# A change to a kernel

A Trainium2 kernel in raw Bass. Each change is traced through the code before it is run; then its result is given, and at the end why.

## The inputs

From the reference program:

~~~python
D_MODEL = 1024
BATCH = 1
SEQ = 512
DEPTH = 4
N_MIXERS = 3
EXPAND = 2
D_INNER = EXPAND * D_MODEL
POOL_WINDOWS = (2, 4, 8, 16)
N_POOL_GROUPS = len(POOL_WINDOWS)
POOL_GROUP = D_INNER // N_POOL_GROUPS
CONV_WIDTH = 3
N_HEADS = 16
QK_NOPE_DIM = 128
QK_ROPE_DIM = 64
V_HEAD_DIM = D_INNER // N_HEADS
Q_LORA_RANK = 384
KV_LORA_RANK = 256
MLA_IN_DIM = Q_LORA_RANK + KV_LORA_RANK + QK_ROPE_DIM + D_INNER
ATTN_SCALE = (QK_NOPE_DIM + QK_ROPE_DIM) ** -0.5
ROPE_BASE = 10000.0
Q_BLOCK = 128
NORM_EPS = 1e-6
MAX_POS_OFFSET = 1024
N_POOL = (DEPTH + 2) // 3
N_CONV = (DEPTH + 1) // 3
N_MLA = DEPTH // 3
DEPTH_2 = 2
CHUNK = 64
EPS = 1e-6
ROPE_THETA = 10000.0
SB_HEAD_DIM = 64
SB_WIDTH = D_MODEL // 2
SB_HEADS = SB_WIDTH // SB_HEAD_DIM
DF_HEAD_DIM = 64
DF_WIDTH = D_MODEL - SB_WIDTH
DF_HEADS = DF_WIDTH // (2 * DF_HEAD_DIM)
MIX_WIDTH = SB_WIDTH + DF_WIDTH
PROJ_WIDTH = 3 * SB_WIDTH + 3 * DF_WIDTH
D_FF = 4 * D_MODEL
_drawn_inputs = setup_inputs
def setup_inputs(seed=0):
    out = dict(first_inputs(seed))
    for name, value in second_inputs(seed + 1).items():
        if name != "x":
            out[name + "_2"] = value
    return out
def setup_inputs(seed=0):
    import zlib
    import numpy as np
    out = dict(_drawn_inputs(seed))
    spreads = {}
    factors = {'pool_scale': 3.173,
     'mla_norm': 8.0,
     'mla_q_norm': 8.0,
     'mla_kv_norm': 8.0,
     'attn_norm_2': 4.046,
     'subln_norm_2': 7.638,
     'lam_q2_2': 8.0,
     'mlp_norm_2': 3.677,
     'final_norm_2': 2.827}
    for name, (base, spread) in spreads.items():
        noise = np.random.default_rng([zlib.crc32(name.encode()), seed]).standard_normal(out[name].shape)
        drawn = base * np.exp(spread * noise) if base else spread * noise
        out[name] = __import__('jax').numpy.asarray(drawn.astype(out[name].dtype))
    for name, factor in factors.items():
        out[name] = (out[name] * factor).astype(out[name].dtype)
    return out
~~~

## The kernel

This version passes the check below. Parts that the changes do not touch are left out, as marked.

~~~python
import itertools
import math
from contextlib import ExitStack
import numpy as np
import concourse.bass as bass
from concourse import mybir
F32 = mybir.dt.float32
F32R = mybir.dt.float32r
I32 = mybir.dt.int32
ALU = mybir.AluOpType
ACT = mybir.ActivationFunctionType
AXX = mybir.AxisListType.X
S = 512
# ... lines 14 to 62 left out
CONV_BLOCKS = (2, 3, 4, 5, 6, 8, 9, 10, 11, 12, 13, 14)
# ... lines 64 to 89 left out
        self.do = handle
        self.sems = sems
        self.past = {}
    def wait_ge(self, name, value):
        if value > self.past.get(name, 0):
            self.past[name] = value
            self.do.wait_ge(self.sems[name], value)
# ... lines 97 to 102 left out
    def mark(self, name, *results, by=1):
        self.total[name] += by
        for r in results:
            assert r not in self.value or r[0] in ("accfree", "wfree", "stored"), r
            self.value[r] = (name, self.total[name])
        return self.sems[name], by
    def at(self, *result):
        if self.known is None:
            return "act", 0
        return self.known[result]
def unit_table(D):
# ... lines 114 to 134 left out
    for i2 in range(8):
        for i in (2 * i2, 2 * i2 + 1):
            if i in CONV_BLOCKS:
# ... lines 138 to 145 left out
            for off, nm in ((16, "cc"), (32, "ch"), (0, "cb"), (48, "cz")):
# ... lines 147 to 197 left out
        for at, now in flips:
# ... lines 199 to 204 left out
def temp_table():
# ... lines 206 to 228 left out
    for i2 in range(8):
        for i in (2 * i2, 2 * i2 + 1):
# ... lines 231 to 233 left out
            add(("cz", i))
# ... lines 235 to 269 left out
def program(nc, D, out):
    ctx = ExitStack()
    with ctx:
# ... lines 273 to 285 left out
        def over(name, cols, at, dt=F32):
# ... lines 287 to 302 left out
        R = sb("r", S)
# ... lines 304 to 317 left out
        conv_first = {unit["cp", i, 0]: i for i in CONV_BLOCKS}
# ... lines 319 to 331 left out
        def temp(*key):
            n = temps[key][0]
            return TF[n][:, PAD:PAD + S]
# ... lines 335 to 359 left out
        CV = (S1[:, 0:S], S1[:, S:2 * S])
        CB = (S2[:, 0:S], S2[:, S:2 * S])
# ... lines 362 to 387 left out
        def pe_program(handle, c):
# ... lines 389 to 552 left out
            def conv_layer():
                for i2 in range(8):
                    for i in (2 * i2, 2 * i2 + 1):
                        if i in CONV_BLOCKS:
# ... lines 557 to 564 left out
                        xgemm(1, "cb", i)
                        xgemm(1, "cz", i)
# ... lines 567 to 1052 left out
        def act_program(handle, c):
# ... lines 1054 to 1093 left out
            def root(use, n, log=False):
# ... lines 1095 to 1105 left out
                if log:
                    dst = own_temp(act, at, "rs", *use[1:])
                    act.wait_ge(*at("root", use))
                    act.do.activation(dst, t, ACT.Exp, scale=-0.5).then_inc(
                        *mark("act", ("rstd", use), ("tfree",) + rt_key(use)))
# ... lines 1111 to 1169 left out
            def conv_layer(done):
                def tap(i):
                    act.wait_ge(*at("ch", i))
                    if i > 1:
                        act.wait_ge(*at("cb", i - 2))
                    act.do.activation(CV[i % 2], temp("ch", i), ACT.Copy, scale=vcol("conv_w2", i)).then_inc(
                        *mark("act", ("cv2", i)))
                def gate(i):
                    t = temp("cz", i)
                    act.wait_ge(*at("czr", i))
                    act.do.activation(t, t, ACT.Silu).then_inc(*mark("act", ("czs", i)))
                def y_out(i):
                    y_high("co", i // 8, i % 8, temp("cz", i), ("czy", i))
# ... lines 1183 to 1193 left out
                def first_sum(i):
                    act.wait_ge(*at("czy", i - 2))
                    act.wait_ge(*at("mm", "c", i, "Q1"))
                    act.do.activation(CB[i % 2][:, 0:256], ps("cA", i)[:, 0:256], ACT.Copy).then_inc(
                        *mark("act", ("ca1", i)))
                def second_sums(i):
                    act.wait_ge(*at("mm", "c", i, "Q6"))
                    act.do.activation(CB[i % 2][:, 256:512], ps("cA", i)[:, 0:256], ACT.Copy).then_inc(
                        *mark("act", ("ca2", i)))
                    t = own_temp(act, at, "cz", i)
                    act.do.activation(t[:, 256:512], ps("cB", i)[:, 256:512], ACT.Copy).then_inc(
                        *mark("act", ("cc1", i)))
                def seven(i):
                    late = i - 1 in CONV_BLOCKS
# ... lines 1208 to 1221 left out
                def eight(i):
                    late = i - 1 in CONV_BLOCKS
# ... lines 1224 to 1239 left out
                    taking("cb", i)
# ... lines 1241 to 1244 left out
                    taking("cz", i)
# ... lines 1246 to 1250 left out
                for i2 in range(8):
                    for i in (2 * i2, 2 * i2 + 1):
                        if i in CONV_BLOCKS:
# ... lines 1254 to 1411 left out
            def second_layer(l):
# ... lines 1413 to 1419 left out
                def norms():
                    if l:
# ... lines 1422 to 1426 left out
                        act.do.activation(R[:, :], ps("rb")[:, :], ACT.Copy).then_inc(
                            *mark("act", ("rstd", 6), ("psfree", "rb")))
# ... lines 1429 to 1765 left out
        def dve_program(handle, c):
# ... lines 1767 to 1798 left out
            def recip_root(use, dst):
# ... lines 1800 to 1803 left out
                dve.do.reciprocal(dst, temp(*rt_key(use))).then_inc(
                    *mark("dve", ("rstd", use), ("tfree",) + rt_key(use)))
# ... lines 1806 to 1808 left out
            def scaled(dst, st, key, *done):
                dve.wait_ge(*at("mm", *key))
                dve.wait_ge(*at("rstd", st))
                dve.do.tensor_tensor(dst, ps(*key)[:, :], R[:, :], ALU.mult).then_inc(
# ... lines 1813 to 1825 left out
                    if st is not None and st != "mid" and st < 8:
                        x_low(st, m)
                    if st == "mid":
                        low_scaled(XL[m][:, :], x[m][:, :], XH[m][:, :], vcol("attn_norm0", m), ("xh", 4, m),
                                   ("xl", 4, m))
            def load():
                weights(0)
                dve.wait_ge(*at("vec"))
                for m in range(8):
                    x_low(0, m)
                    if m == 1:
                        weights(1)
                weights(2)
                dve.wait_ge(*at("const"))
                dve.do.tensor_copy(identr[:, :], ident)
                dve.do.tensor_copy(onesr[:, :], ones)
                dve.do.tensor_copy(trir[:, :], m_after)
                dve.do.tensor_scalar(hidden[:, :], m_before, 1.0, -NEG, ALU.subtract, ALU.mult).then_inc(
                    *mark("dve", ("ones",)))
            def pool_layer(j, st, out_st):
                sc_name = f"pool_scale{j}"
                for g in range(4):
                    w = 2 ** (g + 1)
                    for i in range(4):
                        taking("u", j, g, i)
                        if g == 0 and i == 0:
                            weights(unit["u", j, 0, 0] + 5)
                        if g == 0 and i == 0:
                            recip_root(st, R[:, :])
                        key = (j, g, i)
                        U = own_temp(dve, at, "U", *key)
                        scaled(U, st, ("u",) + key)
                        dve.wait_ge(*at("pads"))
                        src, names = ("U",) + key, ("B1", "B2")
                        for d in range(g + 1):
                            dst = (names[d % 2],) + key
                            o = own_temp(dve, at, *dst)
                            dve.wait_ge(*mine())
                            dve.do.tensor_tensor(o, temp(*src), shifted(src, 2 ** d), ALU.add).then_inc(*mark("dve"))
                            src = dst
                            if d == 0:
                                weights(unit["u", j, g, i] + AHEAD[i if g == 0 else 4])
                        other = own_temp(dve, at, names[(g + 1) % 2], *key)
                        s = temp(*src)
                        dve.wait_ge(*mine())
                        dve.do.scalar_tensor_tensor(other, s, 1.0 / w, U, ALU.mult, ALU.subtract).then_inc(*mark("dve"))
                        dve.wait_ge(*mine())
                        dve.do.tensor_tensor(other[:, 0:w], s[:, 0:w], const[:, C_CNT + 16 * g:C_CNT + 16 * g + w],
                                             ALU.mult).then_inc(*mark("dve"))
                        dve.wait_ge(*mine())
                        dve.do.tensor_tensor(other[:, 0:w], other[:, 0:w], U[:, 0:w], ALU.subtract).then_inc(
                            *mark("dve", ("pooled",) + key, ("tfree", "U") + key))
                        k = (g % 2) * 8 + i
                        low(G[k + 4][:, :], other, G[k][:, :], ("gh",) + key, ("gl",) + key, ("tfree", "B1") + key,
                            ("tfree", "B2") + key)
                    for i in range(4):
                        taking("z", j, g, i)
                        scaled(PZ[i], st, ("z", j, g, i), ("zr", j, g, i))
                        weights(unit["z", j, g, i] + 3)
                    for i2 in range(2):
                        taking("grp", j, g, i2)
                        for i in (2 * i2, 2 * i2 + 1):
                            key = (j, g, i)
                            t = own_temp(dve, at, "gy", *key)
                            dve.wait_ge(*at("mm", "grp", *key))
                            dve.wait_ge(*at("zs", *key))
                            dve.do.scalar_tensor_tensor(t, ps("grp", *key)[:, :], vcol(sc_name, 4 * g + i), PZ[i],
                                                        ALU.mult, ALU.mult).then_inc(
                                *mark("dve", ("gy",) + key, ("psfree", "grp") + key))
                            yi = (g % 2) * 4 + i
                            low(YL[yi][:, :], t, YH[yi][:, :], ("yh", f"po{j}", g // 2, yi),
                                ("yl", f"po{j}", g // 2, yi), ("tfree", "gy") + key)
                    if g % 2:
                        out_proj(f"po{j}", g // 2, out_st if g == 3 else None)
            def conv_layer():
                def taps(i):
                    a = CV[i % 2]
                    dve.wait_ge(*at("cv2", i))
                    dve.do.scalar_tensor_tensor(a, shifted(("ch", i), 1), vcol("conv_w1", i), a, ALU.mult,
                                                ALU.add).then_inc(*mark("dve"))
# ... lines 1906 to 1922 stand in the diff
                    dve.wait_ge(*at("xg", k))
                    dve.do.tensor_tensor(t1, y[:, 0:256], y[:, 256:512], ALU.subtract).then_inc(
                        *mark("dve", ("tc1", k)))
                    dve.do.tensor_tensor(t3, y4[:, 256:512], y[:, 256:512], ALU.subtract)
                    dve.wait_ge(*at("tc1", k))
                    dve.do.scalar_tensor_tensor(t2, t1, -1.0, y4[:, 256:512], ALU.mult, ALU.subtract).then_inc(
                        *mark("dve", ("tc2", k)))
                    dve.wait_ge(*at("tc2", k))
                    dve.do.scalar_tensor_tensor(t4, t2, -1.0, y4[:, 0:256], ALU.mult, ALU.subtract).then_inc(
                        *mark("dve", ("tcs", k)))
                def t_low(k):
                    low(TC[k][:, 1024:2048], TX[k % 2][:, :], TC[k][:, 0:1024], ("tch", k), ("tcl", k))
                def w_sum(i):
                    dve.wait_ge(*at("raw", unit["cp", i, 0]))
                    dve.wait_ge(*at("wS1", i))
                    if i - 2 in CONV_BLOCKS:
                        dve.wait_ge(*at("wS4", i - 2))
                    dve.do.tensor_tensor(conv_sum(i, "S2"), conv_sum(i, "S1"), raw[slots[unit["cp", i, 0]][0]][:, 0:512],
                                         ALU.add).then_inc(*mark("dve", ("ws", i, 0)))
                def third_sum(i):
                    t = temp("cz", i)
                    dve.wait_ge(*at("mm", "c", i, "Q7"))
                    dve.wait_ge(*at("cc1", i))
                    dve.do.tensor_tensor(t[:, 256:512], ps("cA", i)[:, 0:256], t[:, 256:512], ALU.add).then_inc(
                        *mark("dve", ("ca3", i)))
                def upper(i):
                    o = CB[i % 2]
                    dve.wait_ge(*at("mm", "c", i, "Q3"))
                    dve.wait_ge(*at("ca2", i))
                    dve.do.tensor_tensor(o, ps("cB", i)[:, :], o, ALU.add).then_inc(
                        *mark("dve", ("cup", i), ("psfree", "cB", i)))
                def lower(i):
                    t = temp("cz", i)
                    dve.wait_ge(*at("ca3", i))
                    dve.do.scalar_tensor_tensor(t[:, 256:512], t[:, 256:512], -1.0, R[:, 256:512], ALU.mult, ALU.mult)
                    dve.wait_ge(*at("mm", "c", i, "Q4"))
                    dve.do.scalar_tensor_tensor(t[:, 0:256], ps("cA", i)[:, 0:256], -1.0, R[:, 0:256], ALU.mult,
                                                ALU.mult).then_inc(*mark("dve", ("czr", i), ("psfree", "cA", i)))
                def gated(i):
                    o = CB[i % 2]
                    dve.wait_ge(*at("cup", i))
                    dve.wait_ge(*at("cv", i))
                    dve.do.tensor_tensor(o, o, CV[i % 2], ALU.mult).then_inc(*mark("dve", ("cb", i)))
                def joined(i):
                    dve.wait_ge(*at("mm", "cc", i))
                    dve.wait_ge(*at("r2"))
                    dve.do.tensor_tensor(CD, ps("cc", i)[:, :], CR2, ALU.mult).then_inc(*mark("dve", ("psfree", "cc", i)))
                def product(i):
                    t = own_temp(dve, at, "ch", i)
                    dve.wait_ge(*at("mm", "ch", i))
                    dve.wait_ge(*at("psfree", "cc", i))
                    dve.do.tensor_tensor(t, ps("ch", i)[:, :], CD, ALU.mult).then_inc(
                        *mark("dve", ("ch", i), ("psfree", "ch", i)))
                def seven(i):
                    late = i - 1 in CONV_BLOCKS
                    if late:
                        product(i - 1)
                        lower(i - 1)
                    weights(unit["cp", i, 0] + LOOK)
                    if late:
                        taps(i - 1)
# ... lines 1984 to 1990 stand in the diff
                    third_sum(i)
                    upper(i)
                    if i + 1 in CONV_BLOCKS:
                        w_sum(i + 1)
                    if late:
                        y_out(i - 1)
                    taking("ch", i)
                    weights(unit["cp", i, 3] + LOOK)
                def eight(i):
                    late = i - 1 in CONV_BLOCKS
                    if late:
                        product(i - 1)
                        lower(i - 1)
                    taking("cc", i)
                    if i == 0:
                        recip_root(1, R[:, :])
                        dve.wait_ge(*mine())
                        dve.do.tensor_tensor(CR2, R[:, :], R[:, :], ALU.mult).then_inc(*mark("dve", ("r2",)))
# ... lines 2009 to 2015 stand in the diff
                    joined(i)
                    taking("ch", i)
                    product(i)
                    taps(i)
                    if late:
                        y_out(i - 1)
                    if i == 1:
                        t_low(2)
                        t_sums(3)
                    taking("cb", i)
                    dve.wait_ge(*at("mm", "cb", i))
                    dve.wait_ge(*at("cv", i))
                    if i > 1:
                        dve.wait_ge(*at("czy", i - 2))
                    dve.do.tensor_tensor(CB[i % 2], ps("cb", i)[:, :], CV[i % 2], ALU.mult).then_inc(
                        *mark("dve", ("cb", i), ("psfree", "cb", i)))
                    if i == 0:
                        t_sums(0)
                    if i == 1:
                        t_low(3)
                    if i == 1:
                        w_sum(2)
                    taking("cz", i)
                    t = own_temp(dve, at, "cz", i)
                    scaled(t, 1, ("cz", i), ("czr", i))
# ... lines 2041 to 2047 stand in the diff
                        if i in CONV_BLOCKS:
                            seven(i)
                        else:
                            eight(i)
                    if i2 == 3:
                        out_proj("co", 0, between={1: positions, 2: lambda: angle("sin", SIN[:, :], 0.0, 0.0),
                                                   4: lambda: angle("cos", COS[:, :], 0.25, math.pi / 2),
                                                   6: lambda: w_sum(8)})
                    if i2 == 7:
                        out_proj("co", 1, 2)
            def turn_cos(key, src, need, *done):
                t1 = own_temp(dve, at, "t1", *key)
                for n in need:
                    dve.wait_ge(*at(*n))
                dve.do.tensor_tensor(t1, src, COS[:, :], ALU.mult).then_inc(*mark("dve", ("ta",) + key, *done))
            def turn_low(dst, high_, key):
                for kbs, k0, n in TP:
                    k = key + (kbs[0],)
                    low(dst[:, k0:k0 + n], ps("tp", *k)[:, 0:n], high_[:, k0:k0 + n], ("pth",) + k, ("ptl",) + k,
                        ("psfree", "tp") + k)
            def maxima(blocks, needs, mask, scale, base, done):
                for i, src in enumerate(blocks):
                    dve.wait_ge(*at(*needs[i]))
                    n = src.shape[1]
                    dve.do.tensor_tensor(src[:, n - 128:n], src[:, n - 128:n], mask, ALU.add).then_inc(
                        *mark("dve", ("masked",) + done + (i,)))
                for i, src in enumerate(blocks):
                    dve.wait_ge(*at("masked", *done, i))
                    dve.do.tensor_reduce(sc(base, i), src, AXX, ALU.max).then_inc(*mark("dve"))
                k = len(blocks)
                dve.wait_ge(*mine())
                dve.do.tensor_scalar(sc(base, 4, k), sc(base, 0, k), -scale, None, ALU.mult).then_inc(
                    *mark("dve", ("neg",) + done))
            def positions():
                dve.wait_ge(*at("pos"))
                dve.do.tensor_copy(OB[:, :], POS.bitcast(I32)).then_inc(*mark("dve"))
                dve.wait_ge(*mine())
                dve.do.tensor_scalar(OB[:, :], OB[:, :], const[:, C_INV:C_INV + 1], None, ALU.mult).then_inc(*mark("dve"))
            def angle(nm, r, turn, back):
                dve.wait_ge(*mine())
                dve.do.tensor_scalar(TURNS, OB[:, :], 1.0 / TWO_PI, turn, ALU.mult, ALU.add).then_inc(*mark("dve"))
                dve.wait_ge(*mine())
                dve.do.tensor_scalar(TURNS, TURNS, MAGIC, None, ALU.add).then_inc(*mark("dve"))
                dve.wait_ge(*mine())
                dve.do.tensor_scalar(TURNS, TURNS, MAGIC, None, ALU.subtract).then_inc(*mark("dve"))
                for src, step in ((OB[:, :], C1), (r, C2), (r, C3)):
                    dve.wait_ge(*mine())
                    dve.do.scalar_tensor_tensor(r, TURNS, -step, src, ALU.mult, ALU.add).then_inc(*mark("dve"))
                if back:
                    dve.wait_ge(*mine())
                    dve.do.tensor_scalar(r, r, back, None, ALU.add).then_inc(*mark("dve"))
                dve.wait_ge(*mine())
                dve.do.tensor_scalar(r, r, PI_LO, -PI_LO, ALU.min, ALU.max).then_inc(*mark("dve", ("angle", nm)))
            def mla_layer():
                def latent(nm, n, H, L, src):
                    r = temp("rt", nm)
                    dve.wait_ge(*at("root", nm))
                    dve.do.reciprocal(r, r).then_inc(*mark("dve", ("rstd", nm)))
                    for k in range(n):
                        dve.wait_ge(*at("rstd", nm))
                        dve.do.tensor_tensor(src[k], src[k], r, ALU.mult).then_inc(
                            *mark("dve", ("ln", nm, k), *([("tfree", "rt", nm)] if k == n - 1 else [])))
                        if k:
                            latent_low(nm, k - 1, H, L, src)
                    latent_low(nm, n - 1, H, L, src)
                def latent_low(nm, k, H, L, src):
                    low_scaled(L[k][:, :], src[k], H[k][:, :], vcol(f"{nm}_norm", k), ("lh", nm, k), ("ll", nm, k))
                def rope_low(h):
                    t = temp("t1", "m", h)
                    dve.wait_ge(*at("rqh", h))
                    dve.do.tensor_tensor(RQ[0][64:128, :], t[0:64, :], f(RQ[0][0:64, :]), ALU.subtract)
                    dve.do.tensor_tensor(RQ[1][0:64, :], t[64:128, :], f(RQ[1][64:128, :]), ALU.subtract).then_inc(
                        *mark("dve", ("rql", h), ("rql", h + 1), ("tfree", "t1", "m", h)))
                def q_low(h):
                    low(ql[:, :], ps("qn", h)[:, :], qh[:, :], ("qh", h), ("ql", h), ("psfree", "qn", h))
                def k_low(h):
                    low(kl[:, :], ps("kn", h)[:, :], kh[:, :], ("kh", h), ("kl", h), ("psfree", "kn", h))
                def turned_cos(h):
                    turn_cos(("m", h), ps("qr", h)[:, :], (("cos",), ("mm", "qr", h), ("sw", "m", h)),
                             ("psfree", "qr", h))
# ... lines 2128 to 2163 left out
                recip_root(2, R[:, :])
# ... lines 2165 to 2247 left out
            def second_layer(l):
# ... lines 2249 to 2276 left out
                def both_norms():
# ... lines 2278 to 2280 left out
                    for n, o, r, dst, done in (
                            (0, t, R1, R[:, :], (("rstdr",), ("tfree", "both"))),
# ... lines 2283 to 2287 left out
                def turn_by_norm():
                    dve.wait_ge(*at("rstdr")) if l == 0 else dve.wait_ge(*at("rstd", st))
                    dve.wait_ge(*at("cos2", l))
                    dve.do.tensor_tensor(COS[:, :], COS[:, :], R[:, :], ALU.mult).then_inc(*mark("dve", ("cosr", l)))
# ... lines 2292 to 2299 left out
                def project(nm, k):
                    t = own_temp(dve, at, "pj", l, nm, k)
                    dve.wait_ge(*at("rstdr")) if l == 0 else dve.wait_ge(*at("rstd", st))
                    if nm == "sq":
                        dve.wait_ge(*at("mm", nm, l, k))
                        dve.do.scalar_tensor_tensor(t, ps(nm, l, k)[:, :], 0.125, R[:, :], ALU.mult, ALU.mult).then_inc(
# ... lines 2306 to 2392 left out
                def df_norm(h):
                    dve.wait_ge(*at("rstd", ("df", l, h)))
# ... lines 2395 to 2634 left out
                for qd in range(4):
                    q = 4 * l + qd
                    for n, i in enumerate(FF_ORDER):
                        key = (l, qd, i)
                        taking("f1", *key)
                        if qd == 0 and n == 0:
                            weights(unit["f1", l, 0, 0] + 5)
                            recip_root(st + 1, R[:, :])
                        t = own_temp(dve, at, "ff", *key)
                        dve.wait_ge(*at("mm", "f1", *key))
                        dve.wait_ge(*at("rstd", st + 1))
                        dve.do.scalar_tensor_tensor(t, ps("f1", *key)[:, :], 0.0, R[:, :], ALU.max, ALU.mult).then_inc(
# ... lines 2647 to 2661 left out
                    *mark("dve", ("zsum", tb)))
                z = zblock(half, tb)
                dve.wait_ge(*at("fn"))
                dve.do.tensor_tensor(z, z, FN[:, half * S:half * S + S], ALU.mult).then_inc(*mark("dve", ("zf", tb)))
            def row_second(half, tb):
                z = zblock(half, tb)
                dve.wait_ge(*at("zroot", tb))
                dve.do.reciprocal(sc(28, tb), sc(20, tb)).then_inc(*mark("dve", ("zrec", tb)))
                dve.wait_ge(*mine())
                dve.do.scalar_tensor_tensor(z, z, sc(28, tb), FN[:, half * S:half * S + S], ALU.mult,
                                            ALU.mult).then_inc(*mark("dve", ("o", tb, half)))
            load()
            pool_layer(0, 0, 1)
            conv_layer()
            mla_layer()
            pool_layer(1, 3, "mid")
            second_layer(0)
            second_layer(1)
        def pool_program(handle, c):
            pool = Engine(handle, sems)
            mark, at = c.mark, c.at
            made = [0]
            def mine():
                return "pool", c.total["pool"]
            def weights(n):
                while made[0] <= min(n, len(units) - 1):
                    k = made[0]
                    made[0] += 1
                    _, ncol, dup, on_pool = units[k]
                    if not on_pool:
                        continue
                    pool.wait_ge(*at("whi", k))
                    r, h, lo = weight_source(k)[0], WH[k % NSPLIT], WL[k % NSPLIT]
                    if dup:
                        hv = h[:, 0:2 * ncol].rearrange("p (k d c) -> p k d c", d=2, c=64)
                        lv = lo[:, 0:2 * ncol].rearrange("p (k d c) -> p k d c", d=2, c=64)
                        rv = r[:, 0:ncol].rearrange("p (k c) -> p k c", c=64)
                        pool.do.tensor_tensor(lv[:, :, 0, :], rv, f(hv[:, :, 0, :]), ALU.subtract)
                        pool.do.tensor_tensor(lv[:, :, 1, :], rv, f(hv[:, :, 1, :]), ALU.subtract).then_inc(
                            *mark("wlop", ("wlo", k)))
                    else:
                        for c0 in range(0, ncol, 256):
                            cc = slice(c0, c0 + 256)
                            p = pool.do.tensor_tensor(lo[:, cc], r[:, cc], f(h[:, cc]), ALU.subtract)
                        p.then_inc(*mark("wlop", ("wlo", k)))
            def taking(*key):
                weights(unit[key] + LOOK)
            def add_square(use, k):
                pool.wait_ge(*at("sqt", use, k))
                pool.wait_ge(*at("acc", use, k - 1))
                pool.do.tensor_tensor(ACC[:, :], ACC[:, :], temp("sq", use, k), ALU.add).then_inc(
                    *mark("pool", ("acc", use, k), ("tfree", "sq", use, k)))
            def turn_sin(key):
                sw = temp("sw", *key)
                pool.wait_ge(*at("sw", *key))
                pool.wait_ge(*at("sinr") if key[0] == "m" else at("sinr", key[0]))
                pool.do.tensor_tensor(sw, sw, SIN[:, :], ALU.mult).then_inc(*mark("pool", ("ts",) + key))
            def turn(key, *done):
                sw, t1 = temp("sw", *key), temp("t1", *key)
                turn_sin(key)
                pool.wait_ge(*at("ta", *key))
                pool.wait_ge(*mine())
                pool.do.tensor_tensor(t1, t1, sw, ALU.add).then_inc(
                    *mark("pool", ("t1",) + key, ("tfree", "sw") + key, *done))
            def out_proj(name, rb, st=None, first=0):
                for m in range(first, 8):
                    taking(name, rb, m)
                    if st is not None and m:
                        add_square(st, m)
                        if st == 4:
                            pool.wait_ge(*at("sq2", m))
                            pool.wait_ge(*at("obsq", m - 1))
                            pool.do.tensor_tensor(OB[:, :], OB[:, :], temp("sq2", m), ALU.add).then_inc(
                                *mark("pool", ("obsq", m), ("tfree", "sq2", m)))
            def pool_layer(j, st):
                for g in range(4):
                    for i in range(4):
                        taking("u", j, g, i)
                    for i in range(4):
                        taking("z", j, g, i)
# ... lines 2742 to 2760 stand in the diff
                        pool.do.tensor_scalar(SIN[:, :], SIN[:, :], const[:, C_SGN:C_SGN + 1], None,
                                              ALU.mult).then_inc(*mark("pool", ("sinr",)))
                out_proj("co", 1, 2)
            def mla_layer():
                def probs(h):
                    for base, qbs in MLA_SETS:
                        pool.wait_ge(*at("rec", "m", h, base))
                        for i, qb in enumerate(qbs):
                            p = PROB[h % 2][:, OFF[qb]:OFF[qb] + 128 * (qb + 1)]
                            t = pool.do.tensor_scalar(p, p, sc(base, 12 + i), None, ALU.mult)
                    t.then_inc(*mark("pool", ("prob", h)))
                taking("lat", 3)
                taking("lat", 4)
                add_square("kv", 1)
                taking("kr")
                turn(("m", "kr"), ("tfree", "kr"))
                taking("lat", 0)
                taking("lat", 1)
                add_square("q", 1)
                taking("lat", 2)
                add_square("q", 2)
                taking("ke", 0)
                taking("vk", 0)
                taking("mz", 0)
                taking("qe", 0)
                turn_sin(("m", 0))
                taking("mz", 1)
                taking("qo", 0)
                probs(0)
                for h in range(1, 15):
                    if h % 2:
                        taking("qe", h + 1)
                        turn_sin(("m", h + 1))
                        probs(h)
                        taking("ke", h + 1)
                        taking("mz", h + 1)
                    else:
                        taking("mz", h + 1)
                        probs(h)
                        taking("qo", h)
                        taking("vk", h)
                    if h == 8:
                        out_proj("mo", 0)
                probs(15)
                for m in range(3):
                    taking("mo", 1, m)
                    if m:
                        add_square(3, m)
                out_proj("mo", 1, 3, 3)
            def second_layer(l):
                st = 4 + 2 * l
                def weight_sum(q, name, first, second, kk):
                    pool.wait_ge(*at(*first))
                    for half in range(2):
                        rows = slice(64 * half, 64 * half + 64)
                        pool.do.dma_start(RB[name][rows, kk * 1024:kk * 1024 + 1024], second[rows, :],
                                          accum_op=ALU.add).then_inc(
                            *mark(f"ff2{name}{kk}", *([("wsrc", q, name, kk)] if half else []), by=16))
                def scale_x(m):
                    if l == 0:
                        pool.wait_ge(*at("rstd", 4))
                        pool.wait_ge(*at("xl", 4, m))
                        pool.do.tensor_tensor(x[m][:, :], x[m][:, :], R1, ALU.mult).then_inc(*mark("pool", ("x", 4, m)))
                def turned(nm, h):
                    turn((l, nm, h))
                def turn_by_norm():
                    pool.wait_ge(*at("rstdr")) if l == 0 else pool.wait_ge(*at("rstd", st))
                    pool.wait_ge(*at("sin2", l))
                    pool.do.tensor_tensor(SIN[:, :], SIN[:, :], R[:, :], ALU.mult).then_inc(*mark("pool", ("sinr", l)))
                taking('v', l, 0, 0, 0)
                taking('v', l, 0, 0, 1)
                turn_by_norm()
                scale_x(0)
                taking('sq', l, 0)
                scale_x(1)
                scale_x(2)
                taking('sk', l, 0)
                scale_x(3)
                scale_x(4)
                taking('v', l, 0, 1, 0)
# ... lines 2841 to 2902 left out
        def sp_program(handle, c):
# ... lines 2904 to 2921 left out
            def bases(i):
                a, b = D["conv_in"][0, i], D["conv_in"][0, 48 + i]
                past = max((n for n in CONV_BLOCKS if n < i and n % 2 == i % 2), default=None)
# ... lines 2925 to 3116 left out
~~~

## The check

Each version is built for the chip and then run in the instruction-level simulator with its race detector on. The run must end, and the outputs must be finite and agree with the reference within bounds. A version can fail by a data race, a semaphore race, a deadlock, NaN or inf, wrong values, a read of memory that it has not written, or a refusal by the build. The simulator fills memory that was never written with NaN and refuses most reads of bytes that still belong to an earlier tile. The race detector takes semaphore waits and drains, with what follows from them, as order. Queue order serves between TensorE's matmuls and transposes, except in the row-tile case below; on another engine it does not order a compute instruction's write after an earlier compute instruction's read, whatever the distance. It also counts as data races, when nothing orders them, two engines on one PSUM bank and 32-partition quadrant, reads included; two matmuls from different row tiles of one tiling mode into one bank and quadrant; and two Pool instructions in which different Q7 cores both read or both write the same 16 partitions, the cores being counted from each operand's start partition. A wait on an engine's compute instruction covers its earlier compute instructions. Most reads of SBUF or PSUM bytes last written under another tensor's name are refused, padding included.

## Change 1, to the kernel above

~~~diff
--- before.py
+++ after.py
@@ -1906,17 +1906,9 @@
                     dve.wait_ge(*mine())
                     dve.do.scalar_tensor_tensor(a, shifted(("ch", i), 2), vcol("conv_w0", i), a, ALU.mult,
                                                 ALU.add).then_inc(*mark("dve", ("cv0", i), ("tfree", "ch", i)))
-                    dve.wait_ge(*at("cv0", i))
-                    dve.wait_ge(*at("rstd", 1))
-                    dve.do.tensor_tensor(a, a, R[:, :], ALU.mult).then_inc(*mark("dve", ("cv", i)))
                 def y_out(i):
                     low(YL[i % 8][:, :], temp("cz", i), YH[i % 8][:, :], ("yh", "co", i // 8, i % 8),
                         ("yl", "co", i // 8, i % 8), ("tfree", "cz", i))
-                def czy(i):
-                    t = temp("cz", i)
-                    dve.wait_ge(*at("czs", i))
-                    dve.wait_ge(*at("cb", i))
-                    dve.do.tensor_tensor(t, t, CB[i % 2], ALU.mult).then_inc(*mark("dve", ("czy", i)))
                 def t_sums(k):
                     y, y4 = COS, SIN
                     t1, t2, t3, t4 = [TX[k % 2][:, 256 * n:256 * n + 256] for n in range(4)]
@@ -1984,7 +1976,6 @@
                     weights(unit["cp", i, 1] + LOOK)
                     if late:
                         gated(i - 1)
-                        czy(i - 1)
                     taking("cc", i)
                     joined(i)
                     weights(unit["cp", i, 2] + LOOK)
@@ -2009,7 +2000,6 @@
                     if late:
                         taps(i - 1)
                         gated(i - 1)
-                        czy(i - 1)
                     if i == 1:
                         t_low(1)
                         t_sums(2)
@@ -2041,7 +2031,6 @@
                     if i == 0:
                         t_low(0)
                         t_sums(1)
-                    czy(i)
                     y_out(i)
                 for i2 in range(8):
                     for i in (2 * i2, 2 * i2 + 1):
@@ -2742,19 +2731,41 @@
                     if g % 2:
                         out_proj(f"po{j}", g // 2, st if g == 3 else None)
             def conv_layer():
+                def taps(i):
+                    pool.wait_ge(*at("cv0", i))
+                    pool.wait_ge(*at("rstd", 1))
+                    pool.do.tensor_tensor(CV[i % 2], CV[i % 2], R[:, :], ALU.mult).then_inc(*mark("pool", ("cv", i)))
+                def gated(i):
+                    t = temp("cz", i)
+                    pool.wait_ge(*at("czs", i))
+                    pool.wait_ge(*at("cb", i))
+                    pool.do.tensor_tensor(t, t, CB[i % 2], ALU.mult).then_inc(*mark("pool", ("czy", i)))
                 def weight_sum(i, name, src, *done):
                     pool.wait_ge(*at("base", i, name))
                     pool.do.dma_start(conv_sum(i, name), src, accum_op=ALU.add).then_inc(
                         *mark(f"conv{name}{i % 2}", *done, by=16))
-                def w_sums(i):
+                def w_first(i):
                     a, b = D["conv_in"][0, i], D["conv_in"][0, 48 + i]
                     weight_sum(i, "S1", b[:, 512:1024], ("wS1", i))
                     weight_sum(i, "S3", a[:, 0:512], ("wS3", i))
+                def w_last(i):
                     pool.wait_ge(*at("ws", i, 0))
                     weight_sum(i, "S4", conv_sum(i, "S2"), ("wS4", i))
                 for i in range(16):
+                    if i + 1 in CONV_BLOCKS and i != 7:
+                        w_first(i + 1)
+                    if i - 1 in CONV_BLOCKS:
+                        taps(i - 1)
+                        gated(i - 1)
+                    if i not in CONV_BLOCKS:
+                        taps(i)
+                    if i == 7:
+                        gated(i)
+                        w_first(8)
                     if i + 1 in CONV_BLOCKS:
-                        w_sums(i + 1)
+                        w_last(i + 1)
+                    if i not in CONV_BLOCKS and i != 7:
+                        gated(i)
                     if i == 7:
                         out_proj("co", 0)
                         pool.wait_ge(*at("sin"))
~~~

### Trace

1. Hunks in order.
 - DVE `taps`: drops the in-place multiply of `CV[i % 2]` by `R`, its waits on `("cv0", i)` and `("rstd", 1)`, and the mark `("cv", i)`. The DVE `czy` helper is dropped, with its waits on `("czs", i)` and `("cb", i)` and the mark `("czy", i)`.
 - DVE `seven`, and both places in `eight`: the `czy` calls go.
 - Pool `conv_layer`: gains `taps` (`CV`, `R`, mark `cv`) and `gated` (`cz` temp, `CB`, mark `czy`), both on the "pool" semaphore. `w_sums` splits into `w_first` (S1, S3) and `w_last` (S4), and the loop is reordered, with a special case at 7. No PSUM bank, shape or unit index changes.

2. Legality. Both new Pool operations are `tensor_tensor` multiplies over SBUF tiles `CV`, `R`, `temp("cz", i)` and `CB`, each spanning all partitions. The Trainium skill says GpSimd cannot access PSUM; no PSUM operand appears. With one start partition, each core stays on its own 16 partitions. `mark("pool", ("cv", i))` and `mark("pool", ("czy", i))` replace the removed DVE marks, so no result is marked twice.

3. Do the new reads see finished data? `taps(i)` waits for `cv0`, the last DVE tap, and for `rstd` 1, the write of `R`. Pool `gated(i)` waits for `czs` (ACT Silu on the same temp) and `cb` (the DVE product in `CB`). Every operand has its producer's wait.

4. Do the consumers still wait? DVE `gated` has `dve.wait_ge(*at("cv", i))`, and `eight` waits for `cv` before its `cb` product. ACT `y_out` passes `("czy", i)` to `y_high`. DVE `y_out` waits on `yh`, an ACT mark that follows `czy`, so its read of the temp follows the Pool write transitively. The DVE `tfree` of `cz` comes later still.

5. Can a buffer be overwritten under Pool?
 - `CV[i%2]`: ACT `tap(i)` has `act.wait_ge(*at("cb", i - 2))`, and `cb(i-2)` waited for `cv(i-2)`.
 - `CB[i%2]`: ACT `first_sum(i)` waits for `czy(i-2)`; DVE `upper(i)` follows through `ca2`. In `eight`, blocks 7 and 15 wait for `czy(5)` and `czy(13)`; blocks 0 and 1 are first users.
 - `R`: its next printed write is `recip_root(2, R[:, :])`. `recip_root` waits on the root of use 2 in unseen lines; the norm needs the second `co` projection, whose inputs include `yh` of block 15, after `czy(15)`. A wait on that Pool mark covers the earlier `cv(15)`.

6. Which DVE orderings came from the removed waits? In `seven`, `czy` forced a self-wait on `cb(i-1)` before `joined(i)` overwrote `CD`, last read by `product(i-1)`. The question is whether that write after read is now bare. Between them `taps(i-1)` remains; it waits for `cv2(i-1)`, whose ACT tap waited for `ch(i-1)`, the mark of `product(i-1)`. In `eight`, `taps` likewise stands between one product and the next `joined`. Ordered.

7. `TX` during blocks 0 and 1. `t_low(0)` reads `TX[0]` in block 0, after `czr(0)`, and `t_sums(2)` overwrites it in block 1. Between them `t_sums(1)` waits for `tc1` of 1, a DVE mark after `t_low(0)`. `t_low(1)` reads `TX[1]`; `t_sums(3)` rewrites it after `t_sums(2)` waited for its own `tc1`. ACT's reads of `TX` are covered because `t_low(k)` needs `tch`. The removed waits carried none of this.

8. Did anyone use `czy` as proof of earlier DVE work? Pool `czy(i)` waits for `cb(i)` and, through `czs`, `czr(i)`. In `seven` the old `czy` came right after DVE `gated`, so the coverage matches. In `eight(0)` only `t_low(0)` and `t_sums(1)` fall outside; `t_low(0)` marks `tcl` and `t_sums(1)` marks `tcs`. Some consumers of those marks are left out.

9. Deadlock, first trips. Pool at 0: `taps(0)`, `gated(0)`. DVE `eight(0)` gives `cv0`, receives `cv`, gives `cb` and `czr`; ACT gives `czs`. Pool at 1: `w_first(2)`, `taps(1)`, `w_last(2)`, `gated(1)`. DVE `eight(1)` gets `cv(1)`, then `w_sum(2)` (needing `wS1(2)`, already issued), then `scaled` for `czr(1)`. `w_last(2)` needs `ws(2)`, which precedes `czr(1)`, so the order agrees on both engines.

10. Pool at 3: `w_first(4)`, `taps(2)`, `gated(2)`, `w_last(4)`. DVE `seven(3)`: `product(2)`, `lower(2)`, `taps(2)`, `gated(2)`, `joined(3)`, `third_sum`, `upper`, `w_sum(4)`, `y_out(2)`. `w_sum(4)` needs `wS1(4)` and `wS4(2)`; the latter was issued at Pool trip 1. ACT `first_sum(4)` needs `czy(2)`, given before `w_last(4)`. If `gated(2)` had followed `w_last(4)` nothing would break either, since `ws(4)` depends on block 3.

11. Trip 7. `w_sum(8)` runs only inside DVE `out_proj("co", 0, ...)`, after `y_out(7)`, which needs `czy(7)`. A Pool `w_last(8)` ahead of `gated(7)` would be a cycle. The code has `if i == 7: gated(i); w_first(8)` before `w_last(8)`, and the later `gated` excludes 7. No cycle. Trip 15: `taps(14)`, `gated(14)`, `taps(15)`, `gated(15)`, then the projection; each block from 0 to 15 is gated once.

12. Remaining doubt: `w_first(i+1)` now stands before `taps(i-1)`, so DVE `gated(i-1)` waits behind `base(i+1, "S1")` and `base(i+1, "S3")`. The SP lines are mostly left out; the printed part shows `past` as the previous block of the same parity, i-1 here. Matmuls of block i-1 needing `wS4(i-1)` got it at trip i-2, and `lower(i-1)` already precedes. Whether SP issues those bases behind a weight load that needs progress inside `seven(i)` is not visible. No printed line makes a cycle.

13. The S1, S3 and S4 accumulate DMAs keep their `base` waits, and S4 keeps `("ws", i, 0)`. Each name and parity receives its increments in the same sequence as before.

14. Weighing: no printed access is left unordered, and values are unchanged since the same products run on another engine. The riskiest new access is Pool's read of `CB` against the next fill, closed by `act.wait_ge(*at("czy", i - 2))`. The residual risk is a cycle through the unseen SP order in step 12. The forecast is a pass.

Verdict before the run: it passes the check (chance of passing: 76 in 100).

### Result

The version passed the check. It also gave the right result on a Trainium2 chip.

## Why change 1 passed

A near version deadlocked:

~~~text
DeadlockException: Deadlock detected!
simulate(): machine quiescent with 14 timeline(s) still parked — deadlock:
  Core 0: DVE waits for PL, PL waits for ACT, ACT waits for DVE.
  Core 0: DVE is stuck at I-6918 (TensorTensor, kernel.py:1932): s_convS10 (Sem136) is 0 and must be >= 16. PL I-1131 (DMACopy, kernel.py:2745) would add 16, but comes 2 instructions after I-1128, where PL is stuck; 6 more instructions would add to it.
  Core 0: PL is stuck at I-1128 (EventSemaphore, just before kernel.py:2742): s_act (Sem150) is 95 and must be >= 96. ACT I-2639 (Activation, kernel.py:1180) w
~~~

From that version to this one:

~~~diff
--- before.py
+++ after.py
@@ -2745,11 +2745,14 @@
                     pool.do.dma_start(conv_sum(i, name), src, accum_op=ALU.add).then_inc(
                         *mark(f"conv{name}{i % 2}", *done, by=16))
-                def w_sums(i):
+                def w_first(i):
                     a, b = D["conv_in"][0, i], D["conv_in"][0, 48 + i]
                     weight_sum(i, "S1", b[:, 512:1024], ("wS1", i))
                     weight_sum(i, "S3", a[:, 0:512], ("wS3", i))
+                def w_last(i):
                     pool.wait_ge(*at("ws", i, 0))
                     weight_sum(i, "S4", conv_sum(i, "S2"), ("wS4", i))
                 for i in range(16):
+                    if i + 1 in CONV_BLOCKS and i != 7:
+                        w_first(i + 1)
                     if i - 1 in CONV_BLOCKS:
                         taps(i - 1)
@@ -2757,8 +2760,11 @@
                     if i not in CONV_BLOCKS:
                         taps(i)
-                    if i not in CONV_BLOCKS:
+                    if i == 7:
                         gated(i)
+                        w_first(8)
                     if i + 1 in CONV_BLOCKS:
-                        w_sums(i + 1)
+                        w_last(i + 1)
+                    if i not in CONV_BLOCKS and i != 7:
+                        gated(i)
                     if i == 7:
                         out_proj("co", 0)
~~~

The place most likely to break is Pool's trip 1. `w_first(2)` issues the S1 accumulate, `w_last(2)` follows, and `gated(1)` comes last.

DVE's `eight(1)` runs `w_sum(2)`, which waits on `wS1`, before `scaled(t, 1, ("cz", i), ("czr", i))`. ACT's `gate(1)` needs that `czr`, and Pool's `gated(1)` needs its `czs`.

The near version put `gated(i)` ahead of `w_sums(i + 1)`, so three engines waited in a ring. DVE sat on `s_convS10` at 0, which needed 16 and names S1 for even blocks. Its first user is block 2; even blocks 2 to 14 give seven DMAs, the blocked one plus the message's "6 more". Pool sat on `s_act` at 95, needing 96, and ACT waited on DVE. Line 2742 is the multiply in Pool's `gated` and line 1180 the Silu in ACT's `gate`, so the awaited mark is `czs`, and it is block 1's because `gated(1)` stands right before the first S1 DMA. The message is cut off before it names what ACT waits for; by the code, that Silu waits for `czr`.

Trip 7 needs the opposite order: `w_sum(8)` runs inside DVE's `out_proj("co", 0, ...)`, after `y_out(7)`, which through `yh` needs `czy(7)`. Hence `if i == 7:` puts `gated(7)` before `w_last(8)`. The opposite order there was not run.

The deciding rule comes from code and message: each engine issues in program order, so no wait may stand, in one engine's queue, ahead of an instruction that the awaited increment itself depends on.

The trace in hindsight. Step 9 decided it: `w_first(2)` before `gated(1)` lets `w_sum(2)` run ahead of `czr`. Step 11 adds the opposite order at trip 7. Step 10's aside that "nothing would break either" if `gated(2)` followed `w_last(4)` is not run and rests partly on ACT's left-out order in `seven`. Steps 4, 5, 8 and 12 lean on left-out lines: `low`, the wait in `recip_root`, the `tcs` and `tcl` consumers, and the SP issue order. The pass settles step 12's doubt about a cycle through `base` for the simulated run, and the chip gave the right result.

To carry over. When work moves to an engine whose queue also issues DMAs that another engine awaits, trace the issue order on each trip, special blocks included: a DMA must not sit behind a wait whose producer needs that DMA.
